# A change to a kernel

A Trainium2 kernel in Tile for eight cores. Each change is traced through the code before it is run; then its result is given, and at the end why.

## The inputs

From the reference program:

~~~python
D_MODEL = 1024
BATCH = 1
SEQ = 1024
DEPTH = 1
D_MIX = D_MODEL
GDN_HEADS = 4
GDN_DK = 128
GDN_DV = 128
MLSTM_HEADS = 4
MLSTM_DK = 128
MLSTM_DV = 128
N_DIR = 2
CONV_K = 5
CHUNK = 64
PEER_HEADS = 8
PEER_NKEYS = 128
PEER_N = PEER_NKEYS * PEER_NKEYS
PEER_DKEY = 256
PEER_TOPK = 16
PEER_BLOCK = 128
EPS = 1e-6
GDN_QK = GDN_HEADS * GDN_DK
GDN_V = GDN_HEADS * GDN_DV
ML_QK = MLSTM_HEADS * MLSTM_DK
ML_V = MLSTM_HEADS * MLSTM_DV
SPLIT_SIZES = (GDN_QK, GDN_QK, GDN_V, GDN_V, N_DIR * GDN_HEADS, N_DIR * GDN_HEADS,
               ML_QK, ML_QK, ML_V, ML_V, N_DIR * MLSTM_HEADS, N_DIR * MLSTM_HEADS)
D_IN = sum(SPLIT_SIZES)
kernel_name = "hybrid_gdn_mlstm_peer_block"
_drawn_inputs = setup_float32
def setup_float32(seed: int = 0) -> dict:
    key = jax.random.key(0)
    ks = jax.random.split(key, 20)
    f32 = jnp.float32
    nrm = lambda k, shp, sc: jax.random.normal(k, shp, f32) * sc
    dt = jnp.exp(jax.random.uniform(ks[5], (DEPTH, N_DIR, GDN_HEADS), f32,
                                    np.log(1e-3).astype(np.float32), np.log(1e-1).astype(np.float32)))
    return {
        "x": nrm(ks[0], (BATCH, SEQ, D_MODEL), 1.0),
        "norm1_g": 1.0 + nrm(ks[1], (DEPTH, D_MODEL), 0.02),
        "w_in": nrm(ks[2], (DEPTH, D_MODEL, D_IN), D_MODEL ** -0.5),
        "conv_w": nrm(ks[3], (DEPTH, 2 * GDN_QK + GDN_V, CONV_K), CONV_K ** -0.5),
        "gdn_a_log": jnp.log(jax.random.uniform(ks[4], (DEPTH, N_DIR, GDN_HEADS), f32, 1.0, 16.0)),
        "gdn_dt_bias": jnp.log(jnp.expm1(dt)),
        "gdn_norm_g": 1.0 + nrm(ks[6], (DEPTH, GDN_DV), 0.02),
        "mlstm_i_bias": nrm(ks[7], (DEPTH, N_DIR, MLSTM_HEADS), 0.1),
        "mlstm_f_bias": jax.random.uniform(ks[8], (DEPTH, N_DIR, MLSTM_HEADS), f32, 3.0, 6.0),
        "mlstm_norm_g": 1.0 + nrm(ks[9], (DEPTH, ML_V), 0.02),
        "w_out": nrm(ks[10], (DEPTH, D_MIX, D_MODEL), D_MIX ** -0.5),
        "norm2_g": 1.0 + nrm(ks[11], (DEPTH, D_MODEL), 0.02),
        "peer_wq": nrm(ks[12], (DEPTH, D_MODEL, PEER_HEADS * PEER_DKEY), D_MODEL ** -0.5),
        "peer_keys": nrm(ks[13], (DEPTH, PEER_HEADS, 2, PEER_NKEYS, PEER_DKEY // 2), (PEER_DKEY // 2) ** -0.5),
        "peer_u": nrm(ks[14], (DEPTH, PEER_N, D_MODEL), D_MODEL ** -0.5),
        "peer_v": nrm(ks[15], (DEPTH, PEER_N, D_MODEL), PEER_HEADS ** -0.5),
        "normf_g": 1.0 + nrm(ks[16], (D_MODEL,), 0.02),
    }
def setup_float32(seed=0):
    import zlib
    import numpy as np
    out = dict(_drawn_inputs(seed))
    spreads = {}
    factors = {'gdn_norm_g': 35.623,
     'mlstm_i_bias': 7.752,
     'mlstm_norm_g': 41.871,
     'normf_g': 23.404,
     'norm2_g': 16.866}
    for name, (base, spread) in spreads.items():
        noise = np.random.default_rng([zlib.crc32(name.encode()), seed]).standard_normal(out[name].shape)
        drawn = base * np.exp(spread * noise) if base else spread * noise
        out[name] = __import__('jax').numpy.asarray(drawn.astype(out[name].dtype))
    for name, factor in factors.items():
        out[name] = (out[name] * factor).astype(out[name].dtype)
    return out
def setup_inputs():
    return {k: jnp.asarray(v).astype(jnp.bfloat16) for k, v in setup_float32(0).items()}
~~~

## The kernel

This version passes the check below. Parts that the changes do not touch are left out, as marked.

~~~python
import numpy as np
import concourse.bass as bass
import concourse.tile as tile
from concourse import mybir
from concourse.kernels.custom_comms.mesh import tile_mesh_allgather_device, tile_mesh_alltoall_device
dt = mybir.dt
F32, F16, BF, I32 = dt.float32, dt.float16, dt.bfloat16, dt.int32
ALU = mybir.AluOpType
ACT = mybir.ActivationFunctionType
AX = mybir.AxisListType
GROUPS = [list(range(8))]
ALL = ("core_a", "core_b", "hbm")
EPS = 1e-6
DBG = None
def input_shard_spec():
    return {"peer_u": (None, ALL, None), "peer_v": (None, ALL, None)}
def _consts():
    i = np.arange(128)
    ident = np.eye(128)
    bd = lambda s: (i[:, None] // s == i[None, :] // s) * 1.0
    c16 = np.concatenate(
        [
# ... lines 23 to 30 left out
            np.tile(i[None, :], (128, 1)),
# ... lines 32 to 48 left out
    ci = np.concatenate([np.tile(i[None, :], (128, 1)), np.tile(np.array(codes)[None, :], (128, 1))], 1).astype(np.int32)
    return c16, c32, perm, core, ci
def kernel(tc, ins, outs):
    nc = tc.nc
    T, V, S, G, Y = nc.tensor, nc.vector, nc.scalar, nc.gpsimd, nc.sync
# ... lines 54 to 62 left out
    def bc(ap, n):
        return ap.unsqueeze(2).to_broadcast([ap.shape[0], ap.shape[1], n])
    def bcm(ap, n):
        return ap.unsqueeze(1).to_broadcast([ap.shape[0], n, ap.shape[1]])
    v8 = lambda ap: ap.rearrange("p (a b) -> p a b", a=8)
    def dbg(name, ap):
        if DBG is not None:
            DBG(nc, name, ap)
    win = ins["w_in"][0].rearrange("(k p) c -> p k c", p=128)
    x = ins["x"][0]
    cpool = tc.alloc_tile_pool(name="cst", bufs=1)
    c16 = cpool.tile([128, c16n.shape[1]], F16, name="c16")
    c32 = cpool.tile([128, 384], F32, name="c32")
    perm = cpool.tile([128, 128], F16, name="perm")
    core = cpool.tile([128, 16], F32, name="core")
    ci = cpool.tile([128, 178], I32, name="ci")
    id16, J16, m_bd, m_o16, m_o32, m_o64, m_sl, m_iu, iota = (c16[:, 128 * n : 128 * n + 128] for n in range(9))
    id32, tri32, one32 = (c32[:, 128 * n : 128 * n + 128] for n in range(3))
    eps = cpool.tile([128, 1], F32, name="eps")
    V.memset(eps[:], EPS)
    e128 = cpool.tile([128, 1], F32, name="e128")
    V.memset(e128[:], 128 * EPS)
    e1024 = cpool.tile([128, 1], F32, name="e1024")
    V.memset(e1024[:], 1024 * EPS)
    l512 = cpool.tile([128, 1], F32, name="l512")
    V.memset(l512[:], float(np.log(512.0)))
    onesb = cpool.tile([128, 128], BF, name="onesb")
    V.memset(onesb[:], 1.0)
    rs16 = cpool.tile([128, 1], F32, name="rs16")
    lnq = cpool.tile([128, 1], F32, name="lnq")
    V.memset(lnq[:], float(-0.5 * np.log(128.0)))
    big = tc.alloc_tile_pool(name="big", bufs=1)
    UT = big.tile([128, 8, 2048], BF, name="UT")
    keysT = big.tile([128, 16, 128], BF, name="keysT", tag="kt")
    h2T = big.tile([128, 2, 8, 64], F16, name="h2T", tag="h2T")
    S.preload_act_table_set("natural_log_exp_and_others")
    ps = tc.alloc_tile_pool(name="ps", bufs=2, space=bass.MemoryType.PSUM)
    pA = tc.alloc_tile_pool(name="pA", bufs=1)
    pw = tc.alloc_tile_pool(name="pw", bufs=2)
    dpool = tc.alloc_tile_pool(name="dram", bufs=1, space=bass.MemoryType.DRAM)
    def P1():
        return ps.tile([128, 512], F32, tag="b1", name="b1", bufs=5)
    def P16():
        return ps.tile([128, 1024], F16, tag="b1", name="b1h", bufs=5)
    def Q1():
        return ps.tile([128, 512], F32, tag="bg", name="bg", bufs=3)
    def Q16():
        return ps.tile([128, 1024], F16, tag="bg", name="bgh", bufs=3)
    v4 = lambda ap: ap.rearrange("p (a b) -> p a b", a=4)
    HS = [slice(0, 512), slice(512, 1024)]
    with tc.block(name="front", schedule_with_timeline_sim=True):
        Y.dma_start(out=perm[:], in_=permd[bass.ds(dd, 1), :, :].rearrange("a p f -> (a p) f"))
        xs = big.tile([128, 8, 1024], BF, name="xs", tag="hx")
        def ldx(j):
            Y.dma_start(out=xs[:, j, :], in_=x[bass.ds((dd * (7 - 2 * j) + j) * 128, 128), :])
        g1T = cpool.tile([128, 8], BF, name="g1T")
        OFF = [0, 512, 1024, 2064, 2576, 3088]
        Wraw = [pA.tile([128, 8, 128], BF, name=f"W{g}") for g in range(6)]
        Wg = [w[:].bitcast(F16) for w in Wraw]
        Wgt = pA.tile([128, 8, 32], BF, name="Wgt")
        Wvg = pA.tile([128, 8, 160], F16, name="Wvg")
        def ldw(g):
            Y.dma_start(out=Wraw[g][:], in_=win[:, :, bass.ds(hh * 128 + OFF[g], 128)])
        for j in range(4):
            ldx(j)
        S.dma_start(out=g1T[:], in_=ins["norm1_g"][0].rearrange("(k p) -> p k", p=128), allow_slow_non_contiguous=True)
        g2T = cpool.tile([128, 8], BF, name="g2T")
        S.dma_start(out=g2T[:], in_=ins["norm2_g"][0].rearrange("(k p) -> p k", p=128), allow_slow_non_contiguous=True)
        S.dma_start(out=core[:], in_=cored[bass.ds(pid, 1), :, :].rearrange("a p f -> (a p) f"))
# ... lines 132 to 139 left out
        xo = pA.tile([128, 1024], BF, name="xo")
        Y.dma_start(out=xo[:], in_=x[bass.ds(pid * 128, 128), :])
        Y.dma_start(out=c16[:], in_=c16d[:, :])
        cw = pA.tile([128, 3, 5], BF, name="cw")
        for g in range(3):
            Y.dma_start(out=cw[:, g, :], in_=ins["conv_w"][0][bass.ds(hh * 128 + 512 * g, 128), :])
        bia = pA.tile([128, 4, 8], BF, name="bia")
# ... lines 147 to 151 left out
        Wz8 = big.tile([128, 8, 512], BF, name="Wz0", tag="sc")
        Y.dma_start(out=Wz8[:], in_=win[:, :, 1536:2048])
        Wz9 = [pA.tile([128, 4, 512], BF, name=f"Wz1{hf}", tag=f"z{hf}") for hf in range(2)]
        for hf in range(2):
            Y.dma_start(out=Wz9[hf][:], in_=win[:, hf * 4 : hf * 4 + 4, 3600:4112])
        Y1m = pA.tile([128, 8, 128], F16, name="Y1m")
        Y1g = pA.tile([128, 8, 128], F16, name="Y1g")
        ngr = Y1g[:].rearrange("p a b -> p (a b)")[:, 0:640].bitcast(BF)
        ngb = pA.tile([128, 640], F16, name="ngb")
# ... lines 161 to 167 left out
        ss = pA.tile([128, 9], F32, name="ss")
        rs = pA.tile([128, 9], F32, name="rs")
        def rsqrt(out, in_, scale, tmpname, bias=None):
            t = pw.tile(list(in_.shape), F32, name=tmpname, tag=tmpname)
            S.activation(t[:], in_, ACT.Ln, bias=eps[:], scale=scale)
            if bias is None:
                S.activation(out, t[:], ACT.Exp, scale=-0.5)
            else:
                S.activation(out, t[:], ACT.Exp, scale=-0.5, bias=bias)
        def rsq(out, in_, e):
            S.activation(out, in_, ACT.Ln, bias=e)
            S.activation(out, out, ACT.Exp, scale=-0.5)
        xTa = pA.tile([128, 8, 1024], F16, name="xT", tag="y")
        def xT(k, sl):
            return xTa[:, k, sl]
        G.tensor_tensor(Wvg[:, :, 128:160], Wgt[:], bc(g1T[:], 32), op=ALU.mult)
        G.tensor_tensor(Wvg[:, :, 0:128], Wraw[5][:], bc(g1T[:], 128), op=ALU.mult)
        va = pA.tile([128, 8, 129], F16, name="va")
        V.memset(va[:, :, 128:129], 1.0)
        gsl = pw.tile([128, 32, 8], F32, name="gsl", tag="dmn")
        for g in (1, 0, 2, 3, 4):
            G.tensor_tensor(Wg[g], Wraw[g][:], bc(g1T[:], 128), op=ALU.mult)
        for j in range(8):
            jk = pw.tile([128, 1024], BF, name="jk", tag="dif")
            xn = pw.tile([128, 1024], F16, name="xn", tag="xn")
# ... lines 193 to 218 left out
        weff = pA.tile([128, 3, 5], F32, name="weff")
# ... lines 220 to 222 left out
        dg = pA.tile([128, 3, 5, 128], F16, name="dg", tag="dg")
        def taps(g):
            for tp in range(5):
                V.tensor_scalar(dg[:, g, tp, :], id16, weff[:, g, tp : tp + 1], None, op0=ALU.mult)
        def proj(P, g, n):
            p = P()
            for k in range(8):
                T.matmul(p[:], lhsT=Wg[g][:, k, :], rhs=xT(k, HS[n]), start=k == 0, stop=k == 7)
            return p
        pps, cvs = {}, {}
        def projpad(P, g, n):
            if n == 0:
                pps[g] = pA.tile([128, 1028], F16, name=f"pp{g}", tag=f"pp{g % 2}")
                G.memset(pps[g][:, 0:2], 0.0)
                G.memset(pps[g][:, 1026:1028], 0.0)
            p = proj(P, g, n)
            (V.tensor_copy if g == 2 or n and g == 1 else S.copy)(pps[g][:, 2 + n * 512 : 514 + n * 512], p[:])
        def convsilu(P, g, n):
            if n == 0:
                cvs[g] = pA.tile([128, 1024], F16, name=f"cv{g}")
            c, pp = cvs[g], pps[g]
            p = P()
            for tp in range(5):
                T.matmul(p[:], lhsT=dg[:, g, tp, :], rhs=pp[:, tp + n * 512 : tp + n * 512 + 512], start=tp == 0, stop=tp == 4)
            e = pw.tile([128, 512], F32, name="se", tag="se")
            S.activation(e[:], p[:], ACT.Exp, scale=-1.0)
            S.activation(e[:], e[:], ACT.Ln, bias=1.0)
            S.activation(e[:], e[:], ACT.Exp, scale=-1.0)
            V.tensor_tensor(c[:, HS[n]], p[:], e[:], op=ALU.mult)
        def l2n(P, g, n):
            hs, c = HS[n], cvs[g]
            sq = pw.tile([128, 512], BF, name="sq", tag="dif")
            V.tensor_tensor(sq[:], c[:, hs], c[:, hs], op=ALU.mult)
            rn = pw.tile([128, 512], F32, name="rn", tag="dmn")
# ... lines 257 to 264 left out
        bsel = pA.tile([128, 4, 8], F32, name="bsel")
        V.tensor_tensor(bsel[:], bia[:], bcm(core[:, 2:10], 4), op=ALU.mult)
        b4 = pA.tile([128, 4], F32, name="b4")
        V.reduce_sum(b4[:], bsel[:], axis=AX.X)
        gx = pA.tile([128, 8, 4], F32, name="gx")
        V.reduce_sum(gx[:].rearrange("p a b -> p (a b)"), gsl[:], axis=AX.X)
        zg = pA.tile([128, 8, 4], F32, name="zg")
# ... lines 272 to 275 left out
        sp = pA.tile([128, 8, 4], F32, name="sp")
# ... lines 277 to 280 left out
        ea = pA.tile([128, 1], F32, name="ea")
        S.activation(ea[:], b4[:, 0:1], ACT.Exp)
        gg = pA.tile([128, 8], F32, name="gg")
        V.tensor_scalar(gg[:], sp[:, :, 0], ea[:], -1.0, op0=ALU.mult, op1=ALU.mult)
        ghl = pA.tile([128, 2, 8], F16, name="ghl")
        V.tensor_copy(ghl[:, 0, :], gg[:])
        V.tensor_tensor(ghl[:, 1, :], gg[:], ghl[:, 0, :], op=ALU.subtract)
        beta = pA.tile([128, 8], F32, name="beta")
        S.activation(beta[:], sp[:, :, 1], ACT.Exp, scale=-1.0)
        lf = pA.tile([128, 8], F32, name="lf")
        V.tensor_scalar(lf[:], sp[:, :, 3], -1.0, None, op0=ALU.mult)
        lnb = pA.tile([128, 8], F32, name="lnb")
        V.tensor_scalar(lnb[:], sp[:, :, 1], -1.0, None, op0=ALU.mult)
        nbeta = pA.tile([128, 8], F32, name="nbeta")
        V.tensor_scalar(nbeta[:], beta[:], -1.0, None, op0=ALU.mult)
        cs = pA.tile([128, 32], F32, name="cs")
        gcum, gl = cs[:, 0:8], cs[:, 8:16]
        GQ = pA.tile([128, 8, 256], F16, name="GQ")
        DT = pA.tile([128, 8, 128], F16, name="DT")
        Dm = pA.tile([128, 8, 128], F16, name="Dm")
        eg = pA.tile([128, 8], F32, name="eg")
        gt = pA.tile([128, 8], F32, name="gt")
        egl = pA.tile([128, 8], F32, name="egl")
        nbe = pA.tile([128, 8], F32, name="nbe")
        def cumul():
            pc = P1()
            T.matmul(pc[:, 0:8], lhsT=tri32, rhs=gg[:], start=True, stop=True)
            T.matmul(pc[:, 8:16], lhsT=one32, rhs=gg[:], start=True, stop=True)
            T.matmul(pc[:, 16:24], lhsT=tri32, rhs=lf[:], start=True, stop=True)
            T.matmul(pc[:, 24:32], lhsT=one32, rhs=lf[:], start=True, stop=True)
            V.tensor_copy(cs[:], pc[:, 0:32])
        def decay(n):
# ... lines 313 to 317 left out
            dif = pw.tile([128, 4, 128], F32, name="dif", tag="dif")
            V.tensor_tensor(dif[:], v4(pgb[:]), bc(gcum[:, h4], 128), op=ALU.subtract)
            dmn = pw.tile([128, 4, 128], F32, name="dmn", tag="dmn")
# ... lines 321 to 328 left out
        def colexp():
            S.activation(eg[:], gcum, ACT.Exp)
            S.activation(gt[:], gl, ACT.Exp)
            V.tensor_tensor(egl[:], gl, gcum, op=ALU.subtract)
            S.activation(egl[:], egl[:], ACT.Exp)
            V.tensor_tensor(nbe[:], nbeta[:], eg[:], op=ALU.mult)
            G.tensor_tensor(GQ[:, :, 0:128], bcm(id16, 8), bc(gt[:], 128), op=ALU.mult)
        N = Dm
        QK = DT
        VK = pA.tile([128, 8, 256], F16, name="VK")
        kd = pA.tile([128, 8, 128], F16, name="kd")
        mq = pA.tile([128, 1024], F16, name="mq")
        mk = pA.tile([128, 1024], F16, name="mk")
        gz = pA.tile([128, 2, 4, 128], F16, name="gz")
        pre = pA.tile([128, 9], F32, name="pre")
        Fc = pA.tile([128, 8], F32, name="Fc")
        av = pA.tile([128, 8], F32, name="av")
        avr = pA.tile([8, 128], F32, name="avr")
        exm = pA.tile([1, 9], F32, name="exm")
        Mb = big.tile([128, 1024], F32, name="Mb", tag="x2")
        enm = pA.tile([128, 8], F32, name="enm")
        avd = dpool.tile([8, 128], F32, name="avd")
# ... lines 351 to 368 left out
        def runmax2():
            pm = Q1()
            T.transpose(pm[:, 0:8], avr[:], id32[0:8, 0:8])
            V.tensor_tensor(enm[:], Fc[:], pm[:, 0:8], op=ALU.add)
            S.activation(enm[:], enm[:], ACT.Exp, scale=-1.0)
        Pm = [pA.tile([128, (8 - j) * 128], F16, name=f"Pm{j}") for j in range(8)]
        def decays(j0, n):
            for j in range(j0, j0 + n):
                w = (8 - j) * 128
                S.activation(Pm[j][:, 0:w], Mb[:, j * 128 :], ACT.Exp, scale=-1.0, bias=av[:, j : j + 1])
                G.affine_select(Pm[j][:, 0:128], Pm[j][:, 0:128], pattern=[[1, 128]], compare_op=ALU.is_ge, fill=0.0, base=0, channel_multiplier=-1)
        def qk(hf):
            kT, qT = cvs[1], cvs[0]
            pq = Q1()
            for b in range(4):
                sl = slice((hf * 4 + b) * 128, (hf * 4 + b) * 128 + 128)
                T.matmul(pq[:, b * 128 : b * 128 + 128], lhsT=kT[:, sl], rhs=qT[:, sl], start=True, stop=True)
            h4 = slice(hf * 4, hf * 4 + 4)
            V.tensor_tensor(QK[:, h4, :], v4(pq[:]), DT[:, h4, :], op=ALU.mult)
            G.tensor_tensor(GQ[:, h4, 128:256], v4(qT[:, HS[hf]]), GQ[:, h4, 128:256], op=ALU.mult)
        def ktok():
            ptk = Q16()
            for b in range(8):
                T.transpose(ptk[:, b * 128 : b * 128 + 128], cvs[1][:, b * 128 : b * 128 + 128], id16)
            ktv = pw.tile([128, 8, 128], F16, name="ktv", tag="xn")
            S.copy(ktv[:], v8(ptk[:]))
            G.tensor_tensor(VK[:, :, 128:256], ktv[:], bc(nbe[:], 128), op=ALU.mult)
            G.tensor_tensor(kd[:], ktv[:], bc(egl[:], 128), op=ALU.mult)
        def vtok():
            ptv = Q16()
            for b in range(8):
                T.transpose(ptv[:, b * 128 : b * 128 + 128], cvs[2][:, b * 128 : b * 128 + 128], id16)
            ktv = pw.tile([128, 8, 128], F16, name="ktv", tag="xn")
            S.copy(ktv[:], v8(ptv[:]))
            G.tensor_tensor(VK[:, :, 0:128], ktv[:], bc(beta[:], 128), op=ALU.mult)
        def mproj(g, n):
            p = proj(Q1, g, n)
            if g == 3:
                S.copy(mq[:, HS[n]], p[:])
            else:
                S.mul(mk[:, HS[n]], p[:], 128.0**-0.5)
        hos = {}
        g1f = pA.tile([128, 8], F32, name="g1f")
        G.tensor_copy(g1f[:], g1T[:])
        def own_h():
            jk = pw.tile([128, 1024], BF, name="jk", tag="dif")
            xon = pA.tile([128, 1024], F16, name="xon", tag="NT")
            S.activation(jk[:], xo[:], ACT.Square, accum_out=ss[:, 8:9])
            rsqrt(rs[:, 8:9], ss[:, 8:9], 1.0 / 1024, "rt1")
            V.tensor_scalar(xon[:], xo[:], rs[:, 8:9], None, op0=ALU.mult)
            pt = Q16()
            for k in range(8):
                T.transpose(pt[:, k * 128 : k * 128 + 128], xon[:, k * 128 : k * 128 + 128], id16)
            for k in range(8):
                S.activation(Y1m[:, k, :], pt[:, k * 128 : k * 128 + 128], ACT.Copy, scale=g1f[:, k : k + 1])
# ... lines 424 to 462 left out
        def bg_ml():
            hoT = Y1m
            decays(0, 2)
            def gzmm(n):
                p = Q1()
                for k in range(8):
                    T.matmul(p[:], lhsT=hoT[:, k, :], rhs=Wz8[:, k, :] if n == 0 else Wz9[k // 4][:, k % 4, :], start=k == 0, stop=k == 7)
                t = pw.tile([128, 512], F32, name="gzt", tag="se")
                S.activation(t[:], p[:], ACT.Exp, scale=-1.0)
                S.activation(t[:], t[:], ACT.Ln, bias=1.0)
                S.activation(t[:], t[:], ACT.Exp, scale=-1.0)
                return p, t
            def gzev(n, p, t):
                gv = gz[:, n, :, :]
                if n == 0:
                    V.tensor_tensor(t[:], p[:], t[:], op=ALU.mult)
                    V.tensor_tensor(gv, v4(t[:]), bcm(ngb[:, 0:128], 4), op=ALU.mult)
                else:
                    V.tensor_tensor(gv, v4(t[:]), v4(ngb[:, 128:640]), op=ALU.mult)
            def pmm(j):
                w = (8 - j) * 128
                r = []
                for c0 in range(0, w, 512):
                    cw_ = min(512, w - c0)
                    pq = Q1()
                    T.matmul(pq[:, 0:cw_], lhsT=mk[:, j * 128 : j * 128 + 128], rhs=mq[:, j * 128 + c0 : j * 128 + c0 + cw_], start=True, stop=True)
                    V.tensor_tensor(Pm[j][:, c0 : c0 + cw_], pq[:, 0:cw_], Pm[j][:, c0 : c0 + cw_], op=ALU.mult)
            def pvo(b0, n):
                po = Q1()
                for b in range(b0, b0 + n):
                    o = (b - b0) * 129
                    for j in range(b + 1):
                        T.matmul(po[:, o : o + 129], lhsT=Pm[j][:, (b - j) * 128 : (b - j) * 128 + 128], rhs=va[:, j, :], start=j == 0, stop=j == b)
                dn = pw.tile([128, 3], F32, name="dn", tag="dn")
                d = po[:, 0 : n * 129].rearrange("p (a b) -> p a b", b=129)[:, :, 128]
                V.scalar_tensor_tensor(dn[:, 0:n], d, -1.0, enm[:, b0 : b0 + n], op0=ALU.mult, op1=ALU.max)
                V.tensor_tensor(dn[:, 0:n], d, dn[:, 0:n], op=ALU.max)
                V.reciprocal(dn[:, 0:n], dn[:, 0:n])
                for b in range(b0, b0 + n):
                    o = (b - b0) * 129
                    S.activation(Y1m[:, bass.ds(dd * (7 - 2 * b) + b, 1), :], po[:, o : o + 128].unsqueeze(1), ACT.Copy, scale=dn[:, b - b0 : b - b0 + 1])
            g0 = gzmm(1)
            yield
# ... lines 506 to 534 left out
            R1 = big.tile([128, 2, 8, 128], F16, name="R1", tag="x2")
            hos["R"] = R1
            tile_mesh_alltoall_device(tc, R1[:, 1], Y1m[:], replica_groups=GROUPS)
            yield
        class Bg:
            def __init__(self, *gens):
                self.q = [g() for g in gens]
            def fill(self, n=1):
                while n and self.q:
                    try:
                        next(self.q[0])
                        n -= 1
                    except StopIteration:
                        self.q.pop(0)
            def until(self, left):
                while len(self.q) > left:
                    self.fill()
# ... lines 552 to 570 left out
        NT = pA.tile([128, 8, 128], F16, name="NT")
        Tm, TT, Z, No2 = (pA.tile([128, 8, 128], F16, name=n) for n in ("Tm", "TT", "Z", "No2"))
        PP = pA.tile([128, 2, 8, 128], F16, name="PP")
        Pa, PaT = PP[:, 0], PP[:, 1]
        NN = pA.tile([128, 2, 8, 128], F16, name="NN")
        No = [NN[:, 0], NN[:, 1], No2[:]]
        for hf in range(2):
            h4 = slice(hf * 4, hf * 4 + 4)
            pk = P1()
            for b in range(4):
                sl = slice((hf * 4 + b) * 128, (hf * 4 + b) * 128 + 128)
                T.matmul(pk[:, b * 128 : b * 128 + 128], lhsT=kT[:, sl], rhs=kT[:, sl], start=True, stop=True)
            V.tensor_tensor(N[:, h4, :], v4(pk[:]), Dm[:, h4, :], op=ALU.mult)
            fill()
            ptn = P16()
            for b in range(4):
                T.transpose(ptn[:, b * 128 : b * 128 + 128], N[:, hf * 4 + b, :], id16)
            V.tensor_copy(NT[:, h4, :], v4(ptn[:, 0:512]))
            V.tensor_tensor(Pa[:, h4, :], N[:, h4, :], bcm(m_bd, 4), op=ALU.mult)
            V.tensor_tensor(PaT[:, h4, :], NT[:, h4, :], bcm(m_bd, 4), op=ALU.mult)
            V.tensor_tensor(TT[:, h4, :], PaT[:, h4, :], bcm(id16, 4), op=ALU.add)
            for i, m in enumerate([m_o16, m_o32, m_o64]):
                G.tensor_tensor(No[i][:, h4, :], NT[:, h4, :], bcm(m, 4), op=ALU.mult)
        def mm4(hf, lhs, rhs, add=None):
            p = P1()
            for b in range(4):
                ps_ = p[:, b * 128 : b * 128 + 128]
                if add is not None:
                    T.matmul(ps_, lhsT=id16, rhs=add[:, hf * 4 + b, :], start=True, stop=False)
                T.matmul(ps_, lhsT=lhs[:, hf * 4 + b, :], rhs=rhs[:, hf * 4 + b, :], start=add is None, stop=True)
            return v4(p[:])
        for lv in range(3):
            for hf in range(2):
                h4 = slice(hf * 4, hf * 4 + 4)
                a = mm4(hf, PaT, Pa)
                if lv < 2:
# ... lines 607 to 611 left out
            for hf in range(2):
                h4 = slice(hf * 4, hf * 4 + 4)
                b_ = mm4(hf, Pa, TT)
                V.tensor_tensor(TT[:, h4, :], b_, TT[:, h4, :], op=ALU.add)
                if hf:
                    fill(2)
        for hf in range(2):
            h4 = slice(hf * 4, hf * 4 + 4)
            ptn = P16()
            for b in range(4):
                T.transpose(ptn[:, b * 128 : b * 128 + 128], TT[:, hf * 4 + b, :], id16)
            V.tensor_copy(Tm[:, h4, :], v4(ptn[:, 0:512]))
        for lv in range(3):
            for hf in range(2):
                h4 = slice(hf * 4, hf * 4 + 4)
                a = mm4(hf, No[lv], Tm)
                S.copy(Z[:, h4, :], a)
            fill(2)
            for hf in range(2):
                h4 = slice(hf * 4, hf * 4 + 4)
                if lv < 2:
                    a = mm4(hf, TT, Z, add=Tm)
                b_ = mm4(hf, Z, TT)
                if lv < 2:
                    S.copy(Tm[:, h4, :], a)
                V.tensor_tensor(TT[:, h4, :], b_, TT[:, h4, :], op=ALU.add)
            fill(2)
        dbg("TT", TT[:])
        bg.until(1)
        St = pA.tile([128, 8, 128], F16, name="St", tag="NT")
        UN = pA.tile([128, 8, 256], F16, name="UN", tag="PP")
        MA = pA.tile([128, 8, 256], F16, name="MA", tag="NN")
        v2 = lambda ap: ap.rearrange("p (a b) -> p a b", a=2)
        for i in range(4):
            p = P1()
            for b in (2 * i, 2 * i + 1):
                T.matmul(p[:, b % 2 * 256 : b % 2 * 256 + 256], lhsT=TT[:, b, :], rhs=VK[:, b, :], start=True, stop=True)
            S.copy(UN[:, 2 * i : 2 * i + 2, :], v2(p[:]))
        for i in range(4):
            p = P1()
            for b in (2 * i, 2 * i + 1):
                o = b % 2 * 256
                if i % 2:
                    T.matmul(p[:, o : o + 256], lhsT=id16, rhs=GQ[:, b, :], start=b % 2 == 0, stop=False)
                T.matmul(p[:, o : o + 128], lhsT=UN[:, b, 128:256], rhs=kd[:, b, :], start=i % 2 == 0, stop=i % 2 == 0)
                T.matmul(p[:, o + 128 : o + 256], lhsT=UN[:, b, 128:256], rhs=QK[:, b, :], start=i % 2 == 0, stop=i % 2 == 0 or b % 2 == 1)
            if i % 2:
                S.copy(MA[:, 2 * i : 2 * i + 2, :], v2(p[:]))
            else:
                V.tensor_tensor(MA[:, 2 * i : 2 * i + 2, :], v2(p[:]), GQ[:, 2 * i : 2 * i + 2, :], op=ALU.add)
        for b in range(8):
            if b < 7:
                pS = P1()
                T.matmul(pS[:, 0:128], lhsT=kd[:, b, :], rhs=UN[:, b, 0:128], start=True, stop=b == 0)
                if b:
                    lastS = T.matmul(pS[:, 0:128], lhsT=MA[:, b, 0:128], rhs=St[:, b, :], start=False, stop=True)
                V.tensor_copy(St[:, b + 1, :], pS[:, 0:128])
            po = P1()
            T.matmul(po[:, 0:128], lhsT=QK[:, b, :], rhs=UN[:, b, 0:128], start=True, stop=b == 0)
            if b:
                T.matmul(po[:, 0:128], lhsT=MA[:, b, 128:256], rhs=St[:, b, :], start=False, stop=True)
            S.copy(Y1g[:, bass.ds(dd * (7 - 2 * b) + b, 1), :], po[:, 0:128].unsqueeze(1))
            fill(2)
        bg.until(0)
        wo = []
        for m in range(8):
            wo.append(pA.tile([128, 1024], BF, name=f"wo{m}", tag=f"W{m}" if m < 6 else f"pp{m - 6}"))
            Y.dma_start(out=wo[m][:], in_=ins["w_out"][0][m * 128 : m * 128 + 128, :])
        wqA = pA.tile([128, 4, 2048], BF, name="wqA", tag="y")
# ... lines 681 to 683 left out
        for k in range(4, 8):
            w = pA.tile([128, 2048], BF, name=f"wq{k}", tag=f"z{k - 4}" if k < 6 else f"f{k}")
            wqs.append(w[:])
            Y.dma_start(out=w[:], in_=ins["peer_wq"][0][k * 128 : k * 128 + 128, :])
        R1 = hos["R"]
        tile_mesh_alltoall_device(tc, R1[:, 0], Y1g[:], replica_groups=GROUPS)
        yss = pA.tile([128, 8], F32, name="yss")
        yr = pA.tile([128, 8], F32, name="yr")
        yy = [pA.tile([128, 2, 4, 128], F16, name=f"yy{t}", tag=("TT", "Tm")[t]) for t in range(2)]
        yz = pw.tile([128, 2, 4, 128], F16, name="yz", tag="dmn")
        ysj = pw.tile([128, 128], BF, name="ysj", tag="ysj", bufs=1)
        warm = Q1()
        def keep(n, dep):
            for _ in range(n):
                T.matmul(warm[0 : dep.shape[1], :], lhsT=dep, rhs=c16[:, 0:512], start=True, stop=True)
        def headsum(t):
            Rv = R1[:, t].rearrange("p (h d) f -> p h d f", d=2)
            pys = []
            for n in range(2):
                py = P1()
                T.matmul(py[:], lhsT=id16, rhs=Rv[:, :, 0, :], start=True, stop=False)
                last = T.matmul(py[:], lhsT=J16, rhs=Rv[:, :, 1, :], start=False, stop=True)
                pys.append(py)
            for a in range(4):
                S.activation(ysj[:], pys[0][:, a * 128 : a * 128 + 128], ACT.Square, accum_out=yss[:, 4 * t + a : 4 * t + a + 1])
            V.tensor_tensor(yz[:, t], v4(pys[1][:]), gz[:, t], op=ALU.mult)
            return last
        def headnorm(t):
            y16, yT = yy[t][:, 0], yy[t][:, 1]
            rsq(yr[:, 4 * t : 4 * t + 4], yss[:, 4 * t : 4 * t + 4], e128[:])
            pt = P16()
            V.tensor_tensor(y16[:, 0:2, :], yz[:, t, 0:2], bc(yr[:, 4 * t : 4 * t + 2], 128), op=ALU.mult)
            for a in range(4):
                if a > 1:
                    S.mul(y16[:, a, :], yz[:, t, a, :], yr[:, 4 * t + a : 4 * t + a + 1])
                T.transpose(pt[:, a * 128 : a * 128 + 128], y16[:, a, :], id16)
            V.tensor_copy(yT[:, :, :], v4(pt[:, 0:512]))
        pxs = []
        def outproj(t, n, stop):
            for k in range(4):
                for h in range(4):
                    T.matmul(pxs[n][:, k * 128 : k * 128 + 128], lhsT=wo[t * 4 + h][:, (n * 4 + k) * 128 : (n * 4 + k) * 128 + 128], rhs=yy[t][:, 1, h, :], start=False, stop=stop and k == 3 and h == 3)
# ... lines 726 to 728 left out
        for n in range(2):
            pxs.append(P1())
            for k in range(4):
                T.matmul(pxs[n][:, k * 128 : k * 128 + 128], lhsT=xo[:, (n * 4 + k) * 128 : (n * 4 + k) * 128 + 128], rhs=id16, start=k == 0, stop=False)
        lasty = headsum(0)
        with tc.issue_after(lasty.ins):
# ... lines 735 to 737 left out
        for n in range(2):
            outproj(0, n, True)
        x2T = big.tile([128, 8, 128], F32, name="x2T", tag="x2")
        sqx = pA.tile([128, 8, 128], BF, name="sqx", tag="No2")
        hqT = pA.tile([128, 8, 128], F16, name="hqT", tag="PP")
        rsb = pA.tile([128, 128], F16, name="rsb")
        rsf = pA.tile([1, 128], F32, name="rsf")
        qp = {}
        def qmm(q, k0, k1):
            if k0 == 0:
                qp[q] = Q1()
            for n in range(4):
                for k in range(k0, k1):
                    T.matmul(qp[q][:, n * 128 : n * 128 + 128], lhsT=wqs[k][:, (q * 4 + n) * 128 : (q * 4 + n) * 128 + 128], rhs=hqT[:, k, :], start=n == 0 and k == 0, stop=n == 3 and k == 7)
        for n in range(2):
            k4 = slice(n * 4, n * 4 + 4)
            V.scalar_tensor_tensor(hqT[:, k4, :], v4(pxs[n][:]), 1.0 / 16, bc(g2T[:, k4], 128), op0=ALU.mult, op1=ALU.mult)
            S.activation(sqx[:, k4, :], v4(pxs[n][:]), ACT.Square)
        qmm(0, 0, 4)
        pss = Q1()
# ... lines 758 to 760 left out
        lns = pw.tile([128, 128], F32, name="lns", tag="se")
# ... lines 762 to 764 left out
        h2all = big.tile([128, 2, 8, 512], F16, name="h2all", tag="hx")
        for a in range(2):
            sl = slice(a * 64, a * 64 + 64)
            V.tensor_tensor(h2T[:, a], hqT[:, :, sl], bcm(rsb[:, sl], 8), op=ALU.mult)
        with tc.collective(replica_groups=GROUPS, shared_outs=[h2all[:, 0], h2all[:, 1]], sems=2) as cc:
            for a in range(2):
                cc.remote_dma_broadcast_einops(h2all[:, a], h2T[:, a].rearrange("p k t -> p (k t)"), remote_sem=cc.sems[a], repeat="R p f -> S p R f")
            for a in range(2):
                cc.wait_inc(cc.sems[a], 16, acquire=[h2all[:, a]])
        for n in range(2):
            (S.copy if n else V.tensor_copy)(x2T[:, n * 4 : n * 4 + 4, :], v4(pxs[n][:]))
        prs = P1()
        T.matmul(prs[:, 0:1], lhsT=rsf[0:1, :], rhs=one32[0:1, 0:1], start=True, stop=True)
        V.tensor_copy(rs16[:], prs[:, 0:1])
        sc = big.tile([128, 2048], F32, name="sc", tag="sc")
        def query(q):
            qy = pA.tile([128, 4, 128], F16, name=f"qy{q}", tag=f"Pm{q}")
            qmm(q, 4 if q < 2 else 0, 8)
            p = qp[q]
            S.copy(qy[:], v4(p[:]))
            return qy
        def score(q, qy):
            p = P1()
            for n in range(4):
                T.matmul(p[:, n * 128 : n * 128 + 128], lhsT=qy[:, n, :], rhs=keysT[:, q * 4 + n, :], start=True, stop=True)
            V.scalar_tensor_tensor(v4(sc[:, q * 512 : q * 512 + 512].bitcast(I32)), v4(p[:].bitcast(I32)), -128, bcm(ci[:, 0:128], 4), op0=ALU.bitwise_and, op1=ALU.bitwise_or)
        last = query(0)
        for q in range(1, 4):
# ... lines 793 to 800 left out
    pB = tc.alloc_tile_pool(name="pB", bufs=1)
    pv_ = tc.alloc_tile_pool(name="pv", bufs=3)
    act = pB.tile([128, 4, 8, 16, 32], F16, name="act")
    Vs = pB.tile([128, 16, 1024], BF, name="Vs")
    Y.dma_start(out=Vs[:], in_=ins["peer_v"][0].rearrange("(j p) d -> p j d", p=128))
    gfb = pB.tile([128, 1024], BF, name="gfb")
    S.dma_start(out=gfb[:], in_=ins["normf_g"][:].partition_broadcast(128))
    G.tensor_scalar(gfb[:], gfb[:], 32.0, None, op0=ALU.mult)
    imat = big.tile([128, 128, 16], F16, name="imat", tag="kt")
    G.tensor_copy(imat[:], bc(iota, 16))
    St3 = big.tile([128, 8, 128], F16, name="St3", tag="h2T")
    G.memset(St3[:], 0.0)
    with tc.block(name="up", schedule_with_timeline_sim=True):
        def uphase(j, n):
            p = P1()
            for k in range(8):
                T.matmul(p[:].rearrange("p (r t) -> p r t", r=8), lhsT=UT[:, k, j * 128 : j * 128 + 128], rhs=h2all[:, n, :, k * 64 : k * 64 + 64], start=k == 0, stop=k == 7)
            return S.activation(act[:, 2 * n : 2 * n + 2, :, j, :].rearrange("p q r t -> p r q t"), p[:].rearrange("p (r q t) -> p r q t", r=8, q=2), ACT.Gelu)
        s16 = pB.tile([128, 16, 16], F32, name="s16")
        for g in range(16):
            src = sc[:, g * 128 : g * 128 + 128]
            V.max(out=s16[:, g, 0:8], in_=src)
            sc2 = pv_.tile([128, 128], F32, name="sc2", tag="sc2", bufs=2)
            V.match_replace(out=sc2[:], in_to_replace=s16[:, g, 0:8], in_values=src, imm_value=-3.0e38)
            V.max(out=s16[:, g, 8:16], in_=sc2[:])
        ii = pB.tile([128, 256], I32, name="ii")
        V.tensor_scalar(ii[:], s16[:].rearrange("p a b -> p (a b)").bitcast(I32), 127, None, op0=ALU.bitwise_and)
        idf = pB.tile([128, 8, 2, 16], F16, name="idf")
        V.tensor_copy(idf[:].rearrange("p a b c -> p (a b c)"), ii[:])
        CB = pB.tile([128, 8, 50], F32, name="CB")
        sv = s16[:].rearrange("p (h q) k -> p h q k", q=2)
        off = 0
        for a in range(8):
            nj = 16 // (a + 1)
            V.tensor_tensor(CB[:, :, off : off + nj], sv[:, :, 0, a : a + 1].to_broadcast([128, 8, nj]), sv[:, :, 1, 0:nj], op=ALU.add)
            off += nj
        V.tensor_tensor(CB[:, :, 42:50], sv[:, :, 0, 8:16], sv[:, :, 1, 0:1].to_broadcast([128, 8, 8]), op=ALU.add)
        CBi = CB[:].bitcast(I32)
        V.scalar_tensor_tensor(CBi, CBi, -256, bcm(ci[:, 128:178], 8), op0=ALU.bitwise_and, op1=ALU.bitwise_or)
        best = pB.tile([128, 8, 16], F32, name="best")
        for h in range(8):
            V.max(out=best[:, h, 0:8], in_=CB[:, h, :])
            cb2 = pv_.tile([128, 50], F32, name="cb2", tag="cb2")
# ... lines 844 to 846 left out
        IJ = pB.tile([128, 3, 128], F32, name="IJ")
        gate = IJ[:, 2, :].rearrange("p (a b) -> p a b", a=8)
        V.tensor_tensor(gate, best[:], best[:, :, 0:1].to_broadcast([128, 8, 16]), op=ALU.subtract)
        S.activation(gate, gate, ACT.Exp, scale=rs16[:])
        zs = pB.tile([128, 8], F32, name="zs")
# ... lines 852 to 854 left out
        cI = pB.tile([128, 2, 128], I32, name="cI")
        V.tensor_scalar(cI[:, 0, :], bi, 4, 15, op0=ALU.logical_shift_right, op1=ALU.bitwise_and)
        V.tensor_scalar(cI[:, 1, :], bi, 15, None, op0=ALU.bitwise_and)
        cF = pB.tile([128, 2, 128], F16, name="cF")
        V.tensor_copy(cF[:], cI[:])
        for q in range(2):
            for hf in range(2):
                E = V if q == 0 else G
                eq = pB.tile([128, 64, 16], F16, name=f"eq{q}", tag="eq")
                V.tensor_tensor(eq[:], bc(cF[:, q, hf * 64 : hf * 64 + 64], 16), bcm(iota[:, 0:16], 64), op=ALU.is_equal)
                e4 = eq[:].rearrange("p (h k) i -> p h k i", h=4)
                E.tensor_tensor(e4, e4, idf[:, hf * 4 : hf * 4 + 4, q, :].unsqueeze(2).to_broadcast([128, 4, 16, 16]), op=ALU.mult)
                V.reduce_sum(IJ[:, q, hf * 64 : hf * 64 + 64], eq[:], axis=AX.X)
        dbg("IJ", IJ[:])
        IJT = pB.tile([128, 3, 128], F16, name="IJT")
        Gs, Gr = {}, {}
        def ijt():
            ptj = Q1()
            for q in range(3):
                T.transpose(ptj[:, q * 128 : q * 128 + 128], IJ[:, q, :], id32)
            V.tensor_copy(IJT[:].rearrange("p a b -> p (a b)"), ptj[:, 0:384])
        def gbatch(m):
            q, hf = m // 2, m % 2
            tsl = slice(m * 16, m * 16 + 16)
            if hf == 0:
                Gs[q] = pv_.tile([128, 128, 32], F16, name="Gs", tag="Gs", bufs=2)
            A = pv_.tile([128, 128, 16], F16, name="A", tag="A", bufs=2)
            B = pv_.tile([128, 128, 16], F16, name="B", tag="B", bufs=2)
            V.tensor_tensor(A[:], imat[:], bcm(IJT[:, 0, tsl], 128), op=ALU.is_equal)
            V.tensor_tensor(A[:], A[:], bcm(IJT[:, 2, tsl], 128), op=ALU.mult)
            V.tensor_tensor(B[:], imat[:], bcm(IJT[:, 1, tsl], 128), op=ALU.is_equal)
            for t4 in range(4):
                pgt = Q1()
                for tt in range(4):
                    T.matmul(pgt[:, tt * 128 : tt * 128 + 128], lhsT=B[:, :, t4 * 4 + tt], rhs=A[:, :, t4 * 4 + tt], start=True, stop=True)
                o = hf * 16 + t4 * 4
                (V.tensor_copy if t4 == 3 and m < 5 else S.copy)(Gs[q][:, :, o : o + 4].rearrange("p i t -> p t i"), pgt[:].rearrange("p (t i) -> p t i", t=4))
            if hf == 1:
                Gr[q] = pB.tile([128, 8, 512], F16, name="Gr", tag="gr", bufs=3)
                tile_mesh_alltoall_device(tc, Gr[q][:], Gs[q][:].rearrange("p (s i) t -> p s (i t)", s=8), replica_groups=GROUPS)
        def gmul(q, lo, hi):
            a = act[:, q, :, lo:hi, :].rearrange("p r i t -> p r (i t)")
            V.tensor_tensor(a, a, Gr[q][:, :, lo * 32 : hi * 32], op=ALU.mult)
        Pr = {}
        pp3 = []
        def vphase(q, fill):
            if q == 3:
                Pp = pv_.tile([128, 2, 8, 4, 32], F16, name="Pp3", tag="Gs", bufs=2)
                pp3.append(Pp)
                sel = lambda c: Pp[:, c // 4, :, c % 4, :]
            else:
                Pp = pv_.tile([128, 8, 8, 32], F16, name="Pp", tag="Gs", bufs=2)
                sel = lambda c: Pp[:, :, c, :]
            for c in range(8):
                p = P1()
                for i in range(16):
                    T.matmul(p[:, 0:256].rearrange("p (r t) -> p r t", r=8), lhsT=Vs[:, i, c * 128 : c * 128 + 128], rhs=act[:, q, :, i, :], start=i == 0, stop=i == 15)
                (S.copy if c % 2 or q < 2 else V.tensor_copy)(sel(c), p[:, 0:256].rearrange("p (r t) -> p r t", r=8))
                fill(c)
            if q == 3:
                return
            Pr[q] = pB.tile([128, 8, 256], F16, name="Pr", tag="gr", bufs=3)
            tile_mesh_alltoall_device(tc, Pr[q][:], Pp[:].rearrange("p s c t -> p s (c t)"), replica_groups=GROUPS)
        s3 = pB.tile([128, 4], F32, name="s3")
        of = pB.tile([128, 1024], BF, name="of")
        oall = big.tile([128, 8, 1024], BF, name="oall", tag="hx")
        outv = outs[0][0].rearrange("(r p) f -> p r f", p=128)
        def tsum(q):
            sl = slice(q * 32, q * 32 + 32)
            sm = pv_.tile([128, 4, 256], F32, name="sm", tag="A", bufs=2)
            V.tensor_tensor(sm[:], Pr[q][:, 0:4, :], Pr[q][:, 4:8, :], op=ALU.add)
            V.tensor_tensor(sm[:, 0:2, :], sm[:, 0:2, :], sm[:, 2:4, :], op=ALU.add)
            V.tensor_tensor(sm[:, 0, :], sm[:, 0, :], sm[:, 1, :], op=ALU.add)
            V.tensor_tensor(St3[:, :, sl], sm[:, 0, :].rearrange("p (c t) -> p c t", c=8), x2T[:, :, sl], op=ALU.add)
        xgs = {}
        def tailadd(q, n):
            sl = slice(q * 32, q * 32 + 32)
            if n == 0:
                xgs[q] = pv_.tile([128, 1024], F32, name="xg", tag="B", bufs=2)
            xg = xgs[q]
            if n:
                V.tensor_scalar(s3[sl, 2:3], s3[sl, 0:1], 1024 * EPS, None, op0=ALU.add)
            po = Q1()
            for c in range(4):
                T.matmul(po[:, c * 128 : c * 128 + 128], lhsT=St3[:, n * 4 + c, :], rhs=id16, start=True, stop=True)
            S.activation(of[sl, HS[n]], po[sl, :], ACT.Square, accum_out=s3[sl, n : n + 1])
            V.tensor_tensor(xg[sl, HS[n]], po[sl, :], gfb[sl, HS[n]], op=ALU.mult)
        def tailend(q):
            sl = slice(q * 32, q * 32 + 32)
            xg = xgs[q]
            rsq(s3[sl, 3:4], s3[sl, 1:2], s3[sl, 2:3])
            S.mul(of[sl, 592:1024], xg[sl, 592:1024], s3[sl, 3:4])
            V.tensor_scalar(of[sl, 0:592], xg[sl, 0:592], s3[sl, 3:4], None, op0=ALU.mult)
            tile_mesh_allgather_device(tc, oall[sl, :, :], of[sl, :], "R P F -> S P R F", replica_groups=GROUPS)
            Y.dma_start(out=outv[sl, :, :], in_=oall[sl, :, :])
        def tail(q):
            for n in range(2):
                tailadd(q, n)
            tailend(q)
        for j in range(4):
            uphase(j, 0)
        for j in range(16):
            lastg = uphase(j, 1)
            if 4 <= j + 4 < 16:
                uphase(j + 4, 0)
            if j == 5:
                ijt()
            if j == 15:
                gmul(0, 0, 14)
            if 6 <= j < 14:
                gbatch(j - 6)
        gmul(0, 14, 16)
        with tc.issue_after(lastg.ins):
            S.preload_act_table_set("natural_log_exp_and_others")
    def at(**kw):
        return lambda c: kw[f"c{c}"]() if f"c{c}" in kw else None
    with tc.manual_schedule(engines={mybir.EngineType.PE, mybir.EngineType.Activation, mybir.EngineType.DVE, mybir.EngineType.Pool}):
        vphase(0, at(c2=lambda: gmul(1, 0, 16), c6=lambda: gmul(2, 0, 16)))
        vphase(1, at(c1=lambda: gmul(3, 0, 16), c4=lambda: tsum(0), c6=lambda: tail(0)))
        vphase(2, at(c2=lambda: tsum(1), c4=lambda: tail(1)))
        Pr3 = pB.tile([128, 2, 8, 128], F16, name="Pr3", tag="gr", bufs=3)
        def send(n):
            tile_mesh_alltoall_device(tc, Pr3[:, n], pp3[0][:, n].rearrange("p s c t -> p s (c t)"), replica_groups=GROUPS)
        def tailmm(n):
            p = Q1()
            for r in range(8):
                T.matmul(p[:, 0:128], lhsT=id16, rhs=Pr3[:, n, r, :], start=r == 0, stop=r == 7)
            V.tensor_tensor(St3[:, n * 4 : n * 4 + 4, 96:128], v4(p[:, 0:128]), x2T[:, n * 4 : n * 4 + 4, 96:128], op=ALU.add)
            tailadd(3, n)
        vphase(3, at(c2=lambda: tsum(2), c3=lambda: send(0), c4=lambda: tail(2)))
        send(1)
        tailmm(0)
        warm = Q1()
        for _ in range(7):
            T.matmul(warm[:], lhsT=id16, rhs=c16[:, 0:512], start=True, stop=True)
        tailmm(1)
        tailend(3)
    pv_.release()
    pB.release()
    ps.release()
    big.release()
    cpool.release()
~~~

## The check

Each version is built for the chip and then run in the instruction-level simulator with its race detector on. The run must end, and the outputs must be finite and agree with the reference within bounds. A version can fail by a data race, a semaphore race, a deadlock, NaN or inf, wrong values, a read of memory that it has not written, or a refusal by the build. The simulator fills memory that was never written with NaN and refuses most reads of bytes that still belong to an earlier tile. Tile gives a tile its slot at its first write; tiles of one tag take their slots in the order in which the code first writes them, while other ready work may be reordered; a deadlock over slots is found when the kernel is built.

## Change 1, to the kernel above

~~~diff
--- before.py
+++ after.py
@@ -897,11 +897,13 @@
             V.tensor_tensor(a, a, Gr[q][:, :, lo * 32 : hi * 32], op=ALU.mult)
         Pr = {}
         pp3 = []
+        PARTS = [(0, 4), (4, 6), (6, 8)]
         def vphase(q, fill):
             if q == 3:
-                Pp = pv_.tile([128, 2, 8, 4, 32], F16, name="Pp3", tag="Gs", bufs=2)
-                pp3.append(Pp)
-                sel = lambda c: Pp[:, c // 4, :, c % 4, :]
+                for n, (lo, hi) in enumerate(PARTS):
+                    pp3.append(pv_.tile([128, 8, hi - lo, 32], F16, name=f"Pp3{n}", tag="Gs" if n < 2 else "sc2", bufs=2))
+                part = lambda c: [n for n, (lo, hi) in enumerate(PARTS) if lo <= c < hi][0]
+                sel = lambda c: pp3[part(c)][:, :, c - PARTS[part(c)][0], :]
             else:
                 Pp = pv_.tile([128, 8, 8, 32], F16, name="Pp", tag="Gs", bufs=2)
                 sel = lambda c: Pp[:, :, c, :]
@@ -915,7 +917,7 @@
                 return
             Pr[q] = pB.tile([128, 8, 256], F16, name="Pr", tag="gr", bufs=3)
             tile_mesh_alltoall_device(tc, Pr[q][:], Pp[:].rearrange("p s c t -> p s (c t)"), replica_groups=GROUPS)
-        s3 = pB.tile([128, 4], F32, name="s3")
+        s3 = pB.tile([128, 5], F32, name="s3")
         of = pB.tile([128, 1024], BF, name="of")
         oall = big.tile([128, 8, 1024], BF, name="oall", tag="hx")
         outv = outs[0][0].rearrange("(r p) f -> p r f", p=128)
@@ -927,30 +929,35 @@
             V.tensor_tensor(sm[:, 0, :], sm[:, 0, :], sm[:, 1, :], op=ALU.add)
             V.tensor_tensor(St3[:, :, sl], sm[:, 0, :].rearrange("p (c t) -> p c t", c=8), x2T[:, :, sl], op=ALU.add)
         xgs = {}
-        def tailadd(q, n):
+        def tailadd(q, n, parts):
             sl = slice(q * 32, q * 32 + 32)
             if n == 0:
                 xgs[q] = pv_.tile([128, 1024], F32, name="xg", tag="B", bufs=2)
             xg = xgs[q]
-            if n:
-                V.tensor_scalar(s3[sl, 2:3], s3[sl, 0:1], 1024 * EPS, None, op0=ALU.add)
+            if n == 1:
+                V.tensor_scalar(s3[sl, 3:4], s3[sl, 0:1], 1024 * EPS, None, op0=ALU.add)
+            if n == 2:
+                V.tensor_tensor(s3[sl, 3:4], s3[sl, 3:4], s3[sl, 1:2], op=ALU.add)
+            lo, hi = parts[n]
+            hs = slice(lo * 128, hi * 128)
             po = Q1()
-            for c in range(4):
-                T.matmul(po[:, c * 128 : c * 128 + 128], lhsT=St3[:, n * 4 + c, :], rhs=id16, start=True, stop=True)
-            S.activation(of[sl, HS[n]], po[sl, :], ACT.Square, accum_out=s3[sl, n : n + 1])
-            V.tensor_tensor(xg[sl, HS[n]], po[sl, :], gfb[sl, HS[n]], op=ALU.mult)
-        def tailend(q):
+            for c in range(lo, hi):
+                T.matmul(po[:, (c - lo) * 128 : (c - lo) * 128 + 128], lhsT=St3[:, c, :], rhs=id16, start=True, stop=True)
+            w = (hi - lo) * 128
+            S.activation(of[sl, hs], po[sl, 0:w], ACT.Square, accum_out=s3[sl, n : n + 1])
+            V.tensor_tensor(xg[sl, hs], po[sl, 0:w], gfb[sl, hs], op=ALU.mult)
+        def tailend(q, n):
             sl = slice(q * 32, q * 32 + 32)
             xg = xgs[q]
-            rsq(s3[sl, 3:4], s3[sl, 1:2], s3[sl, 2:3])
-            S.mul(of[sl, 592:1024], xg[sl, 592:1024], s3[sl, 3:4])
-            V.tensor_scalar(of[sl, 0:592], xg[sl, 0:592], s3[sl, 3:4], None, op0=ALU.mult)
+            rsq(s3[sl, 4:5], s3[sl, n : n + 1], s3[sl, 3:4])
+            S.mul(of[sl, 592:1024], xg[sl, 592:1024], s3[sl, 4:5])
+            V.tensor_scalar(of[sl, 0:592], xg[sl, 0:592], s3[sl, 4:5], None, op0=ALU.mult)
             tile_mesh_allgather_device(tc, oall[sl, :, :], of[sl, :], "R P F -> S P R F", replica_groups=GROUPS)
             Y.dma_start(out=outv[sl, :, :], in_=oall[sl, :, :])
         def tail(q):
             for n in range(2):
-                tailadd(q, n)
-            tailend(q)
+                tailadd(q, n, [(0, 4), (4, 8)])
+            tailend(q, 1)
         for j in range(4):
             uphase(j, 0)
         for j in range(16):
@@ -972,23 +979,28 @@
         vphase(0, at(c2=lambda: gmul(1, 0, 16), c6=lambda: gmul(2, 0, 16)))
         vphase(1, at(c1=lambda: gmul(3, 0, 16), c4=lambda: tsum(0), c6=lambda: tail(0)))
         vphase(2, at(c2=lambda: tsum(1), c4=lambda: tail(1)))
-        Pr3 = pB.tile([128, 2, 8, 128], F16, name="Pr3", tag="gr", bufs=3)
+        Pr3 = []
         def send(n):
-            tile_mesh_alltoall_device(tc, Pr3[:, n], pp3[0][:, n].rearrange("p s c t -> p s (c t)"), replica_groups=GROUPS)
+            lo, hi = PARTS[n]
+            Pr3.append(pB.tile([128, 8, (hi - lo) * 32], F16, name=f"Pr3{n}", tag="gr" if n < 2 else "eq", bufs=3 if n < 2 else 1))
+            tile_mesh_alltoall_device(tc, Pr3[n][:], pp3[n][:].rearrange("p s c t -> p s (c t)"), replica_groups=GROUPS)
         def tailmm(n):
+            lo, hi = PARTS[n]
+            w = (hi - lo) * 32
             p = Q1()
             for r in range(8):
-                T.matmul(p[:, 0:128], lhsT=id16, rhs=Pr3[:, n, r, :], start=r == 0, stop=r == 7)
-            V.tensor_tensor(St3[:, n * 4 : n * 4 + 4, 96:128], v4(p[:, 0:128]), x2T[:, n * 4 : n * 4 + 4, 96:128], op=ALU.add)
-            tailadd(3, n)
-        vphase(3, at(c2=lambda: tsum(2), c3=lambda: send(0), c4=lambda: tail(2)))
-        send(1)
+                T.matmul(p[:, 0:w], lhsT=id16, rhs=Pr3[n][:, r, :], start=r == 0, stop=r == 7)
+            V.tensor_tensor(St3[:, lo:hi, 96:128], p[:, 0:w].rearrange("p (a b) -> p a b", a=hi - lo), x2T[:, lo:hi, 96:128], op=ALU.add)
+            tailadd(3, n, PARTS)
+        vphase(3, at(c2=lambda: tsum(2), c3=lambda: send(0), c4=lambda: tail(2), c5=lambda: send(1)))
+        send(2)
         tailmm(0)
+        tailmm(1)
         warm = Q1()
-        for _ in range(7):
+        for _ in range(5):
             T.matmul(warm[:], lhsT=id16, rhs=c16[:, 0:512], start=True, stop=True)
-        tailmm(1)
-        tailend(3)
+        tailmm(2)
+        tailend(3, 2)
     pv_.release()
     pB.release()
     ps.release()
~~~

### Trace

1. The hunks in order.
 - `PARTS` and `vphase(3)`: one tile `Pp3` (tag Gs) becomes three. `Pp30` [128,8,4,32] and `Pp31` [128,8,2,32] use tag Gs. `Pp32` [128,8,2,32] uses tag sc2 in `pv_`.
 - `s3`: 4 columns become 5.
 - `tailadd`, `tailend`, `tail`: column ranges come from `parts`, the running sum moves to column 3 and the result to column 4.
 - `Pr3`: one tile becomes three, with tags gr, gr and eq in `pB`.
 - Sends: send(0) at c3, send(1) at c5, send(2) after the phase. `tailmm` runs for 0, 1 and 2, with five warm matmuls instead of seven.

2. Indices of `sel`. At c=0, `part` gives 0 and local column 0. At c=3 it gives 0 and 3, at c=4 it gives 1 and 0, at c=5 it gives 1 and 1, and at c=7 it gives 2 and 1. The `n` in the comprehension is its own variable. Each selection is [128,8,32], which matches `p[:, 0:256]` viewed as r=8, t=32. send(0) follows the copy of c=3, send(1) that of c=5 and send(2) that of c=7, because `fill(c)` stands after the copy. Every sent byte is written first.

3. Gs slots, two of 8192 B. The order of first writes is Gs0..Gs3, Pp of q=0, 1, 2, then `Pp30`, `Pp31`. `Pp30` takes the slot of Pp(1), as the old tile did. `Pp31` is new and needs Pp(2) sent before the copy of c=4 in phase 3. Could that send wait on something later? Its target Pr[2] follows Gr0..Gr3, Pr0, Pr1 in three gr slots, so it needs Gr3, freed by `gmul(3, 0, 16)` at c1 of phase 1. That is earlier in program order on every core, so no cycle forms.

4. gr slots. `Pr30` needs Pr0, last read by tsum(0) in phase 1. `Pr31` needs Pr1, last read by tsum(1) at c2 of phase 2. Both precede send(0) and send(1). `Pr32` follows the four eq tiles in one slot of 64·16·2 = 2048 B and needs 8·64·2 = 1024 B. The last eq reader is a `V.reduce_sum` in the "up" block. No deadlock arises here.

5. Message shapes. For n=0 the source view is [128,8,128] and the destination [128,8,128]. For n=1 and n=2 both are [128,8,64]. `tailmm(2)` multiplies `Pr3[2][:, r, :]`, 64 wide, into `p[:, 0:64]` for r=0..7, starting at r=0 and stopping at r=7. The add views it as [128,2,32] and writes `St3[:, 6:8, 96:128]`. All eight c columns are covered once: 0:4, 4:6, 6:8.

6. The norm. For q<3, n=0 puts the sum of squares in column 0. n=1 makes column 3 = column 0 + 1024·EPS and puts its own sum in column 1. `rsq(s3[sl, 4:5], s3[sl, 1:2], s3[sl, 3:4])` takes the log of column 1 with column 3 as bias, which is the old arithmetic. For q=3, n=2 adds column 1 to column 3 and column 2 enters as the input. The total is columns 0+1+2 plus the constant. `of` and `xg` are filled over 0:512, 512:768, 768:1024. Nothing unwritten is read.

7. Engines and PSUM. The new `V.tensor_tensor` on `s3` has both inputs at start partition 96, so they share a quadrant, and it touches SBUF only. The `xg` multiply has one PSUM input. Each `po` group writes at most 512 fp32 columns of one bank, each 128-column piece with start and stop both true. That is the case the Trainium skill's "PSUM — Partial Sum Buffer" leaves safe, since nothing is accumulated across pieces. `warm` still comes from Q1, after `po` of `tailmm(1)`, and its slot needs only earlier readers.

8. Space. The only growth is tag sc2: `sc2` was 128·4 = 512 B per slot, and `Pp32` is 8·2·32·2 = 1024 B. Slots are sized to the largest tile of the tag, so two slots grow by 1024 B together. `s3` stays inside a 32 B pad. Are those bytes available while `cpool`, `big`, `pB` and `pv_` are all alive?
 - `big`: UT 32768, kt 4096, h2T 2048, hx 16384, x2 4096, sc 8192. Sum 67584.
 - `cpool`, padded to 32 B: c16 2304 (the nine slices), c32 1536, perm 256, core 64, ci 736, six one-column tiles 192, onesb 256, g1T and g2T 64. Sum 5408.
 - `pB`: act 32768, Vs 32768, gfb 2048, s16 1024, ii 1024, idf 512, CB 1600, best 512, IJ 1536, zs 32, cI 1024, cF 512, eq 2048, IJT 768, gr 3·8192 = 24576, s3 32, of 2048. Sum 104832.
 - `pv_` before: sc2 1024, cb2 3·224 = 672, Gs 16384, A 8192, B 8192. Sum 34464. After: 35488.

9. Totals. Before: 67584 + 5408 + 104832 + 34464 = 212288 B. After: 213312 B. The Trainium skill's "SBUF — State Buffer" gives 224 KiB less 16 KiB of descriptor scratch, about 208 KiB, which is 212992 B. The old version has 704 B to spare, and the new one is 320 B over.

10. Does padding alone make the excess? Without it, ci loses 24, the six small tiles 168, g1T and g2T 32, cb2 72 and s3 12, together 308. That leaves 213004 B, still 12 B over. Left-out lines could only add tiles to these pools. The releases of `pA` and `pw` are among the left-out lines and are assumed here, because the old total leaves no room for them.

11. Is 212992 the real line, given the "about"? The front phase gives a second reading. `cpool` and `big` are 72992. `pA` adds up roughly to 122700: y 16384, W0..W5 12288, Pm 9216, PP and NN 8192, z0 and z1 8192, f6 and f7 8192, NT/Tm/TT/Z/No2 10240, and the rest. `pw` is about 16900. The sum is about 212600, again just below 212992. Two phases packed to within a few hundred bytes of the same figure fit that limit.

12. Could `Pp32` fit in the slot without growing it? It is 1024 B against 512 B, and the two slots stay allocated for the life of `pv_`, with A, B, Gs and cb2 beside them. Nothing printed frees a tag early. The pool cannot be placed.

13. Weighing. Indices, sends, slot order and the norm all close (steps 2 to 7). The one fault is the 1024 B growth of tag sc2 against 704 B of room. It is met at build time on every schedule, before anything runs. The remaining doubt is the exact limit, since the excess is only 12 to 320 B. The forecast is a refusal by the build for lack of SBUF space.

Verdict before the run: the build refuses it (chance of passing: 22 in 100).

### Result

The version was refused by the build.

~~~text
ValueError: Not enough space for pool "pv" with 34.65625 kb per partition, max_allocated=0 in MemoryType.SB. There was 34.1875 kb per partition left
Pool allocated at kernel.py:802
~~~

## Trying a fix

Step 8 found it: `Pp32` doubles both `sc2` slots. The message's 34.65625 kb is step 8's 35488 B for `pv`; 34.1875 kb left is 35008 B, 480 B short. The repair can house `Pp32` without growth: tag `A` has two 4096 B slots, and `sm` of `tsum(1)` is finished.

~~~diff
--- before.py
+++ after.py
@@ -902,5 +902,5 @@
             if q == 3:
                 for n, (lo, hi) in enumerate(PARTS):
-                    pp3.append(pv_.tile([128, 8, hi - lo, 32], F16, name=f"Pp3{n}", tag="Gs" if n < 2 else "sc2", bufs=2))
+                    pp3.append(pv_.tile([128, 8, hi - lo, 32], F16, name=f"Pp3{n}", tag="Gs" if n < 2 else "A", bufs=2))
                 part = lambda c: [n for n, (lo, hi) in enumerate(PARTS) if lo <= c < hi][0]
                 sel = lambda c: pp3[part(c)][:, :, c - PARTS[part(c)][0], :]
~~~

`pv` returns to 34464 B, 544 B below the 35008 B left. `Pp32` is first written at c6 of phase 3, after the `sm` of `tsum(2)` at c2, so it takes the slot of `tsum(1)`, whose readers are done; nothing later uses tag `A`. What remains is a second fault in the three sends, which the build never reached: `Pp31` waiting for the send of `Pp` 2, or `Pr32` in the `eq` slot. Both waits point backward, so success is likely. Chance of passing: 86 in 100.

The patched version passed the check.

The run confirms that `Pp32` in tag `A` cures the space fault for the check, and that the slots and the three sends hold there; the patched version was not run on a chip. The patch gives up no part of the change. `Pp32` now waits for the last use of the `sm` of `tsum(1)`, which stands earlier in the code anyway. Tag `B` also has 4096 B slots, but `xg` of q=3 would follow `Pp32` there.

## Why change 1 failed

A tag's slots take the size of its largest tile, and all `bufs` of them stay allocated for the life of the pool. This follows from the pool rules and the `tag=` and `bufs=2` of the printed lines. Before the change the largest tile of `sc2` was 512 B, and `pv` took 34464 B, which fitted with 544 B to spare. A new tile costs no space in a tag whose slots, padded to 32 B, are already large enough for it.

On a chip. The build refuses this version, so no program exists and nothing reaches a chip.

The trace in hindsight. The space sum in steps 8 and 9 decided it, and its pool figure agrees with the message. Step 9 is false in "The old version has 704 B to spare, and the new one is 320 B over": the message gives 544 B and 480 B. Step 13 repeats this with "704 B of room" and "the excess is only 12 to 320 B"; step 10's "still 12 B over" rests on the same 212992 B. The other pools hold the 177824 B summed, which with the 35008 B left makes about 212,800 B, about 160 B less than the 212992 B of step 9. The result settles step 11's doubt about the limit enough for this case, though its front-phase sum rested on rough, partly unprinted totals. The patched version passed, which bears out the slot and send order of steps 3 and 4 for the check.

To carry over. When a tile is moved under an existing tag, multiply the growth of that tag's largest tile by `bufs` and compare it with the room left beside every live pool; here a 1024 B tile in a 512 B tag cost 1024 B against 544 B.
